# Reordered MLP operand preparation on the Vector and Scalar engines, with the last square of the MLP norm deferred

A Trainium2 kernel in raw Bass, reviewed for correctness before it was run.

## The reference

~~~python
import math
import jax, jax.numpy as jnp
from jax import lax
import numpy as np
D_MODEL = 1024
BATCH = 1
SEQ = 256
DEPTH = 2
DEC_BATCH = 1
DEC_SEQ = 512
PAST_LEN = 128
N_MEM = 256
HY_WIDTH = 512
HY_CONV = 3
HY_EMB = 33
HY_BANDS = (HY_EMB - 1) // 2
HY_ORDER = 64
HY_DECAY_TARGET = 1e-2
HY_FAST_PCT = 0.3
HY_SLOW_PCT = 1.5
SSM_WIDTH = 512
SSM_HEAD_DIM = 64
SSM_HEADS = SSM_WIDTH // SSM_HEAD_DIM
SSM_GROUPS = 2
SSM_STATE = 128
SSM_CONV = 5
SSM_CHUNK = 128
BC_WIDTH = SSM_GROUPS * SSM_STATE
XBC_WIDTH = SSM_WIDTH + 2 * BC_WIDTH
MIX_WIDTH = HY_WIDTH + SSM_WIDTH
IN_WIDTH = 3 * HY_WIDTH + SSM_WIDTH + XBC_WIDTH + 2 * SSM_HEADS
XA_HEADS = 4
XA_HEAD_DIM = D_MODEL // XA_HEADS
D_FF = 4 * D_MODEL
EPS = 1e-5
kernel_name = "hyena_ssd_parallel_encoder"
f32 = jnp.float32
def rmsnorm(x, w):
    xf = x.astype(f32)
    y = xf * lax.rsqrt(jnp.mean(xf * xf, axis=-1, keepdims=True) + EPS) * w.astype(f32)
    return y.astype(x.dtype)
def centred_dwconv(x, w, b):
    K = w.shape[0]
    pad = K // 2
    L = x.shape[1]
    xp = jnp.pad(x, ((0, 0), (pad, pad), (0, 0)))
    return sum(xp[:, k:k + L] * w[k] for k in range(K)) + b
def hyena_filters(L, fw1, fb1, fw2, fb2, fw3, fb3, freq):
    t = jnp.linspace(0.0, 1.0, L, dtype=f32)[:, None]
    w = (2.0 * math.pi / L) * jnp.arange(L, dtype=f32)[:, None]
    f = jnp.linspace(1e-4, HY_BANDS - 1, HY_BANDS, dtype=f32)[None, :]
    feats = jnp.concatenate([t, jnp.cos(f * w), -jnp.sin(f * w)], axis=-1)
    fr = freq.astype(f32)
    h = jnp.sin(fr * (feats @ fw1.astype(f32) + fb1.astype(f32)))
    h = jnp.sin(fr * (h @ fw2.astype(f32) + fb2.astype(f32)))
    h = (h @ fw3.astype(f32) + fb3.astype(f32)).reshape(L, 2, HY_WIDTH)
    max_decay = math.log(HY_DECAY_TARGET) / HY_FAST_PCT
    min_decay = math.log(HY_DECAY_TARGET) / HY_SLOW_PCT
    deltas = jnp.abs(jnp.linspace(min_decay, max_decay, HY_WIDTH, dtype=f32))
    h = h * jnp.exp(-t * deltas)[:, None, :]
    return h[:, 0], h[:, 1]
def bidir_long_conv(u, h_fwd, h_bwd):
    L = u.shape[1]
    k = jnp.concatenate([h_fwd, jnp.zeros((1, h_fwd.shape[1]), f32), h_bwd[:0:-1]], axis=0)
    kf = jnp.fft.rfft(k, n=2 * L, axis=0)
    uf = jnp.fft.rfft(u.astype(f32), n=2 * L, axis=1)
    return jnp.fft.irfft(uf * kf[None], n=2 * L, axis=1)[:, :L]
def segsum_exp(a):
    q = a.shape[-1]
    cs = jnp.cumsum(a, axis=-1)
    diff = cs[..., :, None] - cs[..., None, :]
    mask = jnp.tril(jnp.ones((q, q), dtype=bool))
    return jnp.where(mask, jnp.exp(jnp.where(mask, diff, 0.0)), 0.0)
def ssd_scan(x, dt, A, B, C):
    b, l, h, p = x.shape
    g, n = B.shape[2], B.shape[3]
    r = h // g
    q = SSM_CHUNK
    c = l // q
    xd = (x.astype(f32) * dt[..., None]).reshape(b, c, q, g, r, p)
    dA = (dt * A.astype(f32)).reshape(b, c, q, g, r).transpose(0, 3, 4, 1, 2)
    Bc = B.astype(f32).reshape(b, c, q, g, n)
    Cc = C.astype(f32).reshape(b, c, q, g, n)
    a_cs = jnp.cumsum(dA, axis=-1)
    Lmat = segsum_exp(dA)
    cb = jnp.einsum("bclgn,bcsgn->bgcls", Cc, Bc)
    y_diag = jnp.einsum("bgrcls,bcsgrp->bclgrp", cb[:, :, None] * Lmat, xd)
    decay_states = jnp.exp(a_cs[..., -1:] - a_cs)
    states = jnp.einsum("bcsgn,bgrcs,bcsgrp->bcgrpn", Bc, decay_states, xd)
    chunk_decay = jnp.exp(a_cs[..., -1])
    def step(hstate, inp):
        s, d = inp
        return hstate * d[..., None, None] + s, hstate
    h0 = jnp.zeros((b, g, r, p, n), f32)
    _, prev = lax.scan(step, h0, (jnp.moveaxis(states, 1, 0), jnp.moveaxis(chunk_decay, -1, 0)))
    prev = jnp.moveaxis(prev, 0, 1)
    y_off = jnp.einsum("bclgn,bcgrpn,bgrcl->bclgrp", Cc, prev, jnp.exp(a_cs))
    return (y_diag + y_off).reshape(b, l, h, p)
def hybrid_mixer(u, p, i):
    b, L, _ = u.shape
    proj = u @ p["w_in"][i]
    o1 = 3 * HY_WIDTH
    o2 = o1 + SSM_WIDTH
    o3 = o2 + XBC_WIDTH
    hy = centred_dwconv(proj[..., :o1], p["hy_conv_w"][i], p["hy_conv_b"][i])
    x0, x1, v = jnp.split(hy, 3, axis=-1)
    h_fwd, h_bwd = hyena_filters(L, p["hy_fw1"][i], p["hy_fb1"][i], p["hy_fw2"][i], p["hy_fb2"][i],
                                 p["hy_fw3"][i], p["hy_fb3"][i], p["hy_sin_freq"][i])
    z = (v * x1).astype(f32)
    z = bidir_long_conv(z, h_fwd, h_bwd) + z * p["hy_bias"][i].astype(f32)
    y_hy = rmsnorm(x0.astype(f32) * z, p["hy_norm"][i])
    gate = proj[..., o1:o2]
    xbc = jax.nn.silu(centred_dwconv(proj[..., o2:o3], p["ssm_conv_w"][i], p["ssm_conv_b"][i]))
    xs = xbc[..., :SSM_WIDTH].reshape(b, L, SSM_HEADS, SSM_HEAD_DIM)
    Bm = xbc[..., SSM_WIDTH:SSM_WIDTH + BC_WIDTH].reshape(b, L, SSM_GROUPS, SSM_STATE)
    Cm = xbc[..., SSM_WIDTH + BC_WIDTH:].reshape(b, L, SSM_GROUPS, SSM_STATE)
    dt = jax.nn.softplus(proj[..., o3:].astype(f32).reshape(b, L, 2, SSM_HEADS)
                         + p["ssm_dt_bias"][i].astype(f32))
    A = -jnp.exp(p["ssm_A_log"][i].astype(f32))
    y_f = ssd_scan(xs, dt[:, :, 0], A[0], Bm, Cm)
    y_b = ssd_scan(xs[:, ::-1], dt[:, ::-1, 1], A[1], Bm[:, ::-1], Cm[:, ::-1])[:, ::-1]
    y_ssm = y_f + y_b + xs.astype(f32) * p["ssm_D"][i].astype(f32)[:, None]
    y_ssm = rmsnorm(y_ssm.reshape(b, L, SSM_WIDTH) * jax.nn.silu(gate.astype(f32)), p["ssm_norm"][i])
    y = jnp.concatenate([y_hy, y_ssm], axis=-1).astype(u.dtype)
    return y @ p["w_out"][i]
def memory_cross_attention(u, mem_n, w_q, w_kv, w_o):
    b, L, _ = u.shape
    m = mem_n.shape[1]
    q = (u @ w_q).reshape(b, L, XA_HEADS, XA_HEAD_DIM)
    kv = (mem_n @ w_kv).reshape(b, m, 2, XA_HEADS, XA_HEAD_DIM)
    k, v = kv[:, :, 0], kv[:, :, 1]
    s = jnp.einsum("bqhd,bkhd->bhqk", q.astype(f32), k.astype(f32)) * (XA_HEAD_DIM ** -0.5)
    a = jax.nn.softmax(s, axis=-1)
    o = jnp.einsum("bhqk,bkhd->bqhd", a, v.astype(f32)).reshape(b, L, D_MODEL).astype(u.dtype)
    return o @ w_o
def trunk(x, mem, p):
    for i in range(DEPTH):
        x = x + hybrid_mixer(rmsnorm(x, p["norm_mix"][i]), p, i).astype(x.dtype)
        x = x + memory_cross_attention(rmsnorm(x, p["norm_xattn"][i]), rmsnorm(mem, p["norm_mem"][i]),
                                       p["w_q"][i], p["w_kv"][i], p["w_o"][i]).astype(x.dtype)
        hdn = rmsnorm(x, p["norm_mlp"][i]) @ p["w_up"][i]
        x = x + (jnp.square(jax.nn.relu(hdn)) @ p["w_down"][i]).astype(x.dtype)
    return rmsnorm(x, p["norm_final"])
def setup_inputs(seed: int = 0) -> dict:
    key = jax.random.key(seed)
    ks = iter(jax.random.split(key, 40))
    def nrm(shape, scale):
        return scale * jax.random.normal(next(ks), shape, f32)
    def gain(shape):
        return 1.0 + nrm(shape, 0.02)
    dt0 = jnp.exp(jax.random.uniform(next(ks), (DEPTH, 2, SSM_HEADS), f32, math.log(1e-3), math.log(1e-1)))
    dt_bias = dt0 + jnp.log(-jnp.expm1(-dt0))
    a_log = jnp.log(jax.random.uniform(next(ks), (DEPTH, 2, SSM_HEADS), f32, 1.0, 16.0))
    return {
        "x_prompt": nrm((BATCH, SEQ, D_MODEL), 1.0),
        "x_sample": nrm((DEC_BATCH, DEC_SEQ, D_MODEL), 1.0),
        "mem_prompt": nrm((BATCH, N_MEM, D_MODEL), 1.0),
        "mem_sample": nrm((DEC_BATCH, N_MEM, D_MODEL), 1.0),
        "norm_mix": gain((DEPTH, D_MODEL)),
        "w_in": nrm((DEPTH, D_MODEL, IN_WIDTH), D_MODEL ** -0.5),
        "hy_conv_w": nrm((DEPTH, HY_CONV, 3 * HY_WIDTH), HY_CONV ** -0.5),
        "hy_conv_b": nrm((DEPTH, 3 * HY_WIDTH), 0.02),
        "hy_fw1": nrm((DEPTH, HY_EMB, HY_ORDER), HY_EMB ** -0.5),
        "hy_fb1": nrm((DEPTH, HY_ORDER), 0.02),
        "hy_fw2": nrm((DEPTH, HY_ORDER, HY_ORDER), HY_ORDER ** -0.5),
        "hy_fb2": nrm((DEPTH, HY_ORDER), 0.02),
        "hy_fw3": nrm((DEPTH, HY_ORDER, 2 * HY_WIDTH), HY_ORDER ** -0.5),
        "hy_fb3": nrm((DEPTH, 2 * HY_WIDTH), 0.02),
        "hy_sin_freq": gain((DEPTH, HY_ORDER)),
        "hy_bias": nrm((DEPTH, HY_WIDTH), 0.1),
        "hy_norm": gain((DEPTH, HY_WIDTH)),
        "ssm_conv_w": nrm((DEPTH, SSM_CONV, XBC_WIDTH), SSM_CONV ** -0.5),
        "ssm_conv_b": nrm((DEPTH, XBC_WIDTH), 0.02),
        "ssm_dt_bias": dt_bias,
        "ssm_A_log": a_log,
        "ssm_D": gain((DEPTH, SSM_HEADS)),
        "ssm_norm": gain((DEPTH, SSM_WIDTH)),
        "w_out": nrm((DEPTH, MIX_WIDTH, D_MODEL), MIX_WIDTH ** -0.5),
        "norm_xattn": gain((DEPTH, D_MODEL)),
        "norm_mem": gain((DEPTH, D_MODEL)),
        "w_q": nrm((DEPTH, D_MODEL, D_MODEL), D_MODEL ** -0.5),
        "w_kv": nrm((DEPTH, D_MODEL, 2 * D_MODEL), D_MODEL ** -0.5),
        "w_o": nrm((DEPTH, D_MODEL, D_MODEL), D_MODEL ** -0.5),
        "norm_mlp": gain((DEPTH, D_MODEL)),
        "w_up": nrm((DEPTH, D_MODEL, D_FF), D_MODEL ** -0.5),
        "w_down": nrm((DEPTH, D_FF, D_MODEL), D_FF ** -0.5),
        "norm_final": gain((D_MODEL,)),
    }
def reference(x_prompt, x_sample, mem_prompt, mem_sample, norm_mix, w_in, hy_conv_w, hy_conv_b,
              hy_fw1, hy_fb1, hy_fw2, hy_fb2, hy_fw3, hy_fb3, hy_sin_freq, hy_bias, hy_norm,
              ssm_conv_w, ssm_conv_b, ssm_dt_bias, ssm_A_log, ssm_D, ssm_norm, w_out,
              norm_xattn, norm_mem, w_q, w_kv, w_o, norm_mlp, w_up, w_down, norm_final):
    p = dict(norm_mix=norm_mix, w_in=w_in, hy_conv_w=hy_conv_w, hy_conv_b=hy_conv_b,
             hy_fw1=hy_fw1, hy_fb1=hy_fb1, hy_fw2=hy_fw2, hy_fb2=hy_fb2, hy_fw3=hy_fw3, hy_fb3=hy_fb3,
             hy_sin_freq=hy_sin_freq, hy_bias=hy_bias, hy_norm=hy_norm,
             ssm_conv_w=ssm_conv_w, ssm_conv_b=ssm_conv_b, ssm_dt_bias=ssm_dt_bias, ssm_A_log=ssm_A_log,
             ssm_D=ssm_D, ssm_norm=ssm_norm, w_out=w_out,
             norm_xattn=norm_xattn, norm_mem=norm_mem, w_q=w_q, w_kv=w_kv, w_o=w_o,
             norm_mlp=norm_mlp, w_up=w_up, w_down=w_down, norm_final=norm_final)
    y_prompt = trunk(x_prompt, mem_prompt, p)
    y_sample = trunk(x_sample, mem_sample, p)
    return (y_prompt, y_sample)
_drawn_inputs = setup_inputs
def setup_inputs(seed=0):
    import zlib
    import numpy as np
    out = dict(_drawn_inputs(seed))
    spreads = {}
    factors = {'hy_sin_freq': 3.323,
     'hy_norm': 3.898,
     'ssm_D': 8.0,
     'ssm_norm': 3.972,
     'norm_xattn': 8.0,
     'norm_mem': 8.0,
     'norm_mlp': 2.688,
     'norm_final': 2.743}
    for name, (base, spread) in spreads.items():
        noise = np.random.default_rng([zlib.crc32(name.encode()), seed]).standard_normal(out[name].shape)
        drawn = base * np.exp(spread * noise) if base else spread * noise
        out[name] = __import__('jax').numpy.asarray(drawn.astype(out[name].dtype))
    for name, factor in factors.items():
        out[name] = (out[name] * factor).astype(out[name].dtype)
    return out
~~~

## The kernel before

This version passed the check below.

Parts that the change does not touch are left out, as marked.

~~~python
from contextlib import ExitStack
import numpy as np
import concourse.bass as bass
from concourse import mybir
F32 = mybir.dt.float32
F32R = mybir.dt.float32r
ALU = mybir.AluOpType
ACT = mybir.ActivationFunctionType
AX = mybir.AxisListType
P = 128
DEPTH = 2
D = 1024
KT = D // P
LP, LS = 256, 512
T = LP + LS
TT = T // P
NMEM = 256
M2 = 2 * NMEM
HY = 512
SSM = 512
HEADS = 8
GROUPS = 2
XH = 4
XD = D // XH
QUARTERS = 4
EPS = 1e-5
NEG = -1e30
SEQS = ((0, 2), (2, 6))
SEGS = ((0, LP), (LP, T))
HALVES = ((0, T // 2), (T // 2, T))
AT = 512 - T // 2
C_IN, C_GATE, C_OUT, C_V0, C_K, C_V1, C_O, C_MLP = 0, 20, 24, 32, 36, 44, 48, 56
QUERY = 8
FAST = QUARTERS
CH = C_MLP + 16 * QUARTERS - 8 * FAST
STREAM = CH + QUERY + 8 * FAST
Q_LOADS = C_O // 2
IN_RAW = (QUERY // 2, QUERY // 4)
MLP_LOADS = tuple(C_MLP // 2 + n for n in IN_RAW)
LOADS = tuple(CH // 2 + 2 * FAST + n for n in IN_RAW)
AHEAD = 2
T_IN, T_OUT, T_K, T_O, T_MLP = 0, 20, 28, 36, 44
TILES = T_MLP + 64 - 8 * FAST
HALF_T = T // 2
N_FEAT, N_WIN, N_FWD, N_INV = 0, 1, 4, 8
DFT = N_INV + 3
_off = 0
PAR = {}
# ... lines 49 to 54 left out
NPAR = _off
CONST = {n: i * P for i, n in enumerate(("ident", "upper", "lower", "maskf", "maskb", "ones"))}
# ... lines 57 to 62 left out
NCONST = CONST["eps"] + 1
TWO_PI = 2 * np.pi
PI_PARTS = []
# ... lines 66 to 71 left out
ROUND = 1.5 * 2 ** 23
# ... lines 73 to 79 left out
SCRATCH = 4096
def build_trunk(nc, xT, memT, wstream, dft, fw3, params, consts, yT):
    ctx = ExitStack()
    with ctx:
        def sem(name):
            return ctx.enter_context(nc.semaphore(name))
        oF = SCRATCH + 128
        BASE = oF + 12288
        TB = 4 * KT * T
# ... lines 89 to 102 left out
        X = place("X", [P, KT, T], oX)
# ... lines 104 to 232 left out
        G = [ctx.enter_context(nc.psum_tensor(f"G{i}", [P, 1024], F32)) for i in range(2)]
        M = [ctx.enter_context(nc.psum_tensor(f"M{i}", [P, 1024], F32)) for i in range(2)]
        PS, OUT_BANKS = (G[0], G[1], M[0]), (0, 1, 2, 1, 0, 1, 0, 1)
        MB = [M[0][:, 0:512], M[0][:, 512:1024], M[1][:, 0:512], M[1][:, 512:1024]]
        GB = [G[0][:, 0:512], G[0][:, 512:1024], G[1][:, 0:512], G[1][:, 512:1024]]
# ... lines 238 to 302 left out
        NORMS, ROOTS, COLS = 5, 4, 3
# ... lines 304 to 309 left out
        STEPS = ((0, 2, 3), (1, 5, 4), (0, 3, 4), (1, 4, 3), (0, 4, 5), (1, 3, 2), (0, 0, 1), (1, 1, 0))
        STARTS = (0, 1, 6, 7)
        NS = len(STEPS)
        TILE_ORDER = (0, 1, 4, 5, 2, 3)
        Z_TILES = (((3, 5), (2, 4)), ((3, 5), (2, 4)), ((0,), (1,)), ((1,), (0,)), ((2,), (5,)), ((4,), (3,)))
        K_BANKS, S_BANK, O_BANK = (MB[0], MB[1]), MB[0], MB[1]
        Z_BANKS = ((GB[2], GB[3]), (GB[0], GB[1]))
        Z_PAIRS = [G[i][:, :].rearrange("p (a b) -> p a b", a=2) for i in (1, 0)]
        INV_SAMPLE = MB
        INV_PROMPT = [GB[2 + j // 2][:, (j % 2) * 256:(j % 2) * 256 + 256] for j in range(4)]
        Y_BANKS = (MB[2], MB[3])
        B_BANKS = (MB[0], MB[1], MB[0])
# ... lines 322 to 327 left out
        def _(sp):
# ... lines 329 to 337 left out
            sp.wait_ge(lo_first, 4)
            def chunks(L, first, number, skipped=0):
                with sp.Fori(0, number // AHEAD) as i:
                    for s in range(AHEAD):
# ... lines 342 to 344 left out
            for L in range(DEPTH):
# ... lines 346 to 380 left out
                def query_spare(p):
                    for col in range(2):
                        sp.dma_start(query_quad(p, 1, col), wstream[first + 2 * p + 1][:, col * 512:(col + 1) * 512]).then_inc(
                            raw_b_in[col], 16)
                def query_raw(p, row, freed):
                    sp.wait_ge(q_lo, freed)
                    sp.dma_start(raw[:, row, :], wstream[first + 2 * p + row]).then_inc(raw_in[row], 16)
                sp.wait_ge(psum_free, L * TILES + T_O + 2)
                sp.wait_ge(chunk_used, L * CH + C_O)
# ... lines 390 to 452 left out
        def _(act):
# ... lines 454 to 459 left out
            def high_part(L, c, halves=(0, 1)):
# ... lines 461 to 463 left out
                split(s, L * CH + c, halves)
            def gained(m, ready, dst_hi, gain, sq_n, square_first=False):
                act.wait_ge(*ready)
                if not square_first:
                    act.activation(dst_hi[:, m, :], X[:, m, :], ACT.Copy, scale=gain).then_inc(g_hi, 1)
                act.wait_ge(acc_step, sq_n + 1)
                act.activation(sq[:, 0:T], X[:, m, :], ACT.Square).then_inc(sq_done, 1)
                if square_first:
                    act.activation(dst_hi[:, m, :], X[:, m, :], ACT.Copy, scale=gain).then_inc(g_hi, 1)
# ... lines 473 to 492 left out
            for m in range(KT):
                act.activation(x_sq[:, m, :], X[:, m, :], ACT.Square).then_inc(pre_sq, 1)
            for L in range(DEPTH):
                act.wait_ge(s_par, L * 16 + 16)
# ... lines 497 to 596 left out
                def square_y(t):
                    act.wait_ge(yg_r, L * TT + t + 1)
                    act.activation(gate[:, t, :], ysum[:, t, :], ACT.Square,
                                   accum_out=stat[:, 2, t:t + 1]).then_inc(yg_s, 1)
                    act.wait_ge(yg_s, L * TT + t + 1)
# ... lines 602 to 645 left out
                for n, (a, b) in ((0, SEGS[0]), (4, SEGS[1])):
                    if n:
                        copy_odd(1, q_sample, INV_SAMPLE)
                    for j in range(4):
                        act.wait_ge(yh_r, L * 8 + (n + j + 1))
                        act.activation(yh_sq[j][:, a:b], yf[:, j, a:b], ACT.Square).then_inc(yh_s, 1)
                std(L * COLS + 2)
                for j in range(4):
# ... lines 654 to 656 left out
                for m in range(KT):
                    if m > 1:
                        high_part(L, C_OUT + m)
                    act.wait_ge(psum_free, L * TILES + (T_OUT + m + 3))
                    act.wait_ge(acc_step, L * 24 + m + 1)
                    act.activation(sq[:, 0:T], X[:, m, :], ACT.Square).then_inc(sq_done, 1)
                    act.wait_ge(mem_in[m % 2], L * 64 + 16 * (m // 2 + 1))
                    act.activation(m_hi[:, m, :], mraw[:, m % 2, :], ACT.Copy, scale=par_("g_mem", m)).then_inc(m_hid, 1)
                    if m >= 1:
                        act.wait_ge(mem_s, L * KT + m)
                    act.activation(mem_sq, mraw[:, m % 2, :], ACT.Square).then_inc(mem_q, 1)
                def query_high(j):
                    p, n = divmod(j, 7)
# ... lines 670 to 678 left out
                def query_combine(g, half):
                    n = L * 64 + g * 8
                    b11, _, b21, b22 = q_quads[g // 3]
                    sources = ((b11, 1), (b21, 3), (b22, 4), (t_one, 5), (t_two, 6), (t_three, 7))
                    for i in range(3 * half, 3 * half + 3):
                        src, ready = sources[i]
                        act.wait_ge(c_src, n + ready)
                        act.activation(q_combos[i][0][:, g, :], src[:, 0:HALF_T], ACT.Copy).then_inc(c_hi, 1)
                for m in range(16):
# ... lines 688 to 736 left out
                for s in range(2):
                    act.wait_ge(raw_in[s], 16 * (L * LOADS[s] + Q_LOADS + IN_RAW[s] + 1))
                    for h in range(2):
                        part = slice(h * 512, (h + 1) * 512)
                        act.activation(wlo[:, s, part], raw[:, s, part], ACT.Copy, scale=-1.0).then_inc(neg_done, 1)
                        act.activation(whi[:, s, part], raw[:, s, part], ACT.Copy).then_inc(hi_done, 1)
                for h in range(XH):
                    for i in range(3):
                        act.wait_ge(p_t, L * 12 + (3 * h + i + 1))
                        if h >= 2 and i == 0:
                            act.wait_ge(o_mm, L * 8 + 2 * (h - 1))
                        act.activation(probT[h % 2][:, :, i * 256:(i + 1) * 256],
                                       tr_bank(i).rearrange("p (k t) -> p k t", k=2), ACT.Copy).then_inc(p_tc, 1)
                    if h + 1 < XH:
                        exps(h + 1)
                    for i in range(2):
                        act.wait_ge(o_mm, L * 8 + (2 * h + i + 1))
                        act.activation(B_hi[:, 2 * h + i, :], G[i][:, 256:1024], ACT.Copy).then_inc(o_hi, 1)
                def combine(m):
                    g, i = divmod(m, 2)
                    n = L * 64 + 32 + g * 8
                    for c, ready in (((0, 1), (3, 3)), ((5, 6), (4, 7), (1, 4), (2, 5), (6, 8)))[i]:
                        act.wait_ge(c_src, n + ready)
                        src = b12_b11 if c == 3 else plain[c][:, g, :]
                        act.activation(combos[c][0][:, g, :], src, ACT.Copy).then_inc(c_hi, 1)
                def arrival(q, p):
                    if p % 2 == 0:
                        return raw_in, [L * n + k + 6 * q + p // 2 for n, k in zip(LOADS, MLP_LOADS)]
                    return raw_b_in, [(L * FAST + q) * 2 + 2 * (L + 1) + p // 2] * 2
                def pair_neg(q, p, i):
                    arrived, k = arrival(q, p)
                    row, col = ((0, 0), (0, 1), (1, 1))[i]
                    act.wait_ge(arrived[row], 16 * (k[row] + 1))
                    act.activation(w_low[i][:, :], quad(p, row, col), ACT.Copy, scale=-1.0).then_inc(u_neg[i], 1)
                def weight_high(q, j):
                    U, (p, n) = (L * FAST + q) * 4, divmod(j, 7)
                    s, part = part_of(j)
                    arrived, k = arrival(q, p)
                    U += p
                    if n == 6:
                        act.wait_ge(arrived[1], 16 * (k[1] + 1))
                    if n in (1, 2, 3, 5):
                        act.wait_ge(u_s, 4 * (U + 4 * (L + 1)) + (2, 1, 3, None, 4)[n - 1])
                    src = quad(p, *((0, 0), (1, 0), (0, 0), (0, 0), (0, 1), (0, 0), (1, 1))[n])
                    act.activation(whi[:, s, part], src, ACT.Copy).then_inc(u_hi, 1)
                def square(m):
                    act.wait_ge(psum_free, L * TILES + (T_O + m + 3))
                    act.wait_ge(acc_step, L * 24 + (8 + m) + 1)
                    act.activation(sq[:, 0:T], X[:, m, :], ACT.Square).then_inc(sq_done, 1)
                act.preload_act_table(ACT.Sqrt)
                for m in range(6):
                    high_part(L, C_O + m)
                    combine(m)
                    square(m)
                pair_neg(0, 0, 0)
                pair_neg(0, 0, 1)
                act.wait_ge(half_used, L * CH + C_O + 7)
                weight_high(0, 0)
                combine(6)
                square(6)
                act.wait_ge(chunk_used, L * CH + C_O + 7)
                weight_high(0, 1)
                pair_neg(0, 0, 2)
                act.wait_ge(half_used, L * CH + C_O + 8)
                weight_high(0, 2)
                act.wait_ge(chunk_used, L * CH + C_O + 8)
                weight_high(0, 3)
                combine(7)
                square(7)
                def fast_up(q):
                    U0 = (L * FAST + q) * 4
                    for i in range(28):
# ... lines 809 to 826 left out
                        if n == 4:
                            act.activation(h_buf[1], bank[0][:, 0:HALF_T], ACT.Relu).then_inc(u_c11, 1)
                            act.wait_ge(u_c11, U + 4 * (L + 1) + 1)
                            act.activation(h_buf[1], h_buf[1], ACT.Square).then_inc(u_sq, 1)
                            act.wait_ge(u_sq, U + 1)
                        if n >= 3:
                            k, half, buf, ready = ((1, 1, 0, 1), (0, 0, 1, None), (0, 1, 0, 2), (1, 0, 1, 3))[n - 3]
                            if ready is not None:
                                act.wait_ge(u_h, 3 * U + ready)
                            act.activation(B_hi[:, 2 * (i // 7) + k, half * HALF_T:(half + 1) * HALF_T], h_buf[buf],
                                           ACT.Copy).then_inc(u_hh, 1)
                def mlp_down(q):
                    c = L * CH + C_MLP + 8 * q
                    for m in range(8):
                        s = m % 2
                        last = q == QUARTERS - 1
                        if last and L == DEPTH - 1:
# ... lines 844 to 846 left out
                            act.wait_ge(psum_free, L * TILES + (TILES - 8 + m + 3))
                            act.wait_ge(acc_step, L * 24 + (16 + m) + 1)
                            act.activation(sq[:, 0:T], X[:, m, :], ACT.Square).then_inc(sq_done, 1)
                            continue
                        if last and m == 7:
# ... lines 852 to 854 left out
                        if m < 6 or last:
                            first = MLP_LOADS[s] + 6 * q + 2
                            act.wait_ge(raw_in[s], 16 * (L * LOADS[s] + first + (m + 2) // 2 + 1))
                            split(s, c + m, (1,) if last and m == 7 else (0, 1))
                        else:
# ... lines 860 to 913 left out
        def _(pe):
# ... lines 915 to 919 left out
            def half_in(c, s, h):
# ... lines 921 to 923 left out
                else:
                    pe.wait_ge(lo_in[s][h], c * 8 - 8 * s)
            def tile(c, slot, t, tp, src, ready=None, hook=None, cols=HALVES, ks=(0, KT), hook_at=None, aside=False, only=None):
                if ks[0] == 0:
                    pe.wait_ge(psum_free, t + 1)
                for k in range(*ks):
                    if k in (0, 4):
                        half_in(c, slot, k // 4)
                    if hook is not None and k in (hook_at or (4,)):
                        hook()
                    if ready is not None and ready[0] is u_hl:
                        pe.wait_ge(u_hl, ready[1] + k // 2 * 4 + 3 + k % 2)
                    elif ready is not None:
                        pe.wait_ge(ready[0], ready[1] + (k + 1))
                    w_hi, w_lo = (w[:, slot, k * P:(k + 1) * P] for w in (whi, wlo))
                    if aside:
# ... lines 940 to 969 left out
            for L in range(DEPTH):
                def project(j, ready=None, hook=None, hook_at=None):
                    tile(L * CH + j, j % 2, L * TILES + j, j % 2, xa, ready, hook, hook_at=hook_at)
                def hidden(i):
                    if i == 1:
# ... lines 975 to 986 left out
                def mixer_stat():
                    if next(steps) == 0:
                        pe.wait_ge(s_cst, 32)
                        pe.wait_ge(acc_step, L * 24 + 1)
                        stat_sum()
                    else:
# ... lines 993 to 1223 left out
                inverse_sample(3, itab[:, 1, 512:1024])
                def out_tile(m, ks, ready=None, hook=None, hook_at=None, only=None):
                    t = L * TILES + (T_OUT + (m if m > 2 else min(m, 1)))
                    tile(L * CH + (C_OUT + m), m % 2, t, OUT_BANKS[m], xa, ready, hook, HALVES, ks, hook_at, m == 2,
                         only)
                steps_out = iter((0, 1))
# ... lines 1230 to 1268 left out
                def query_sum():
                    pe.wait_ge(v_ev, L * 8 + 4)
                    pe.wait_ge(acc_step, L * 24 + 9)
                    stat_rows()
                for j in range(8):
# ... lines 1274 to 1352 left out
                def mlp_sum():
                    pe.wait_ge(acc_step, L * 24 + 17)
                    pe.wait_ge(u_c, L * FAST * 12 + 13)
                    stat_rows()
# ... lines 1357 to 1360 left out
                def fast_up(q):
                    U0 = (L * FAST + q) * 4
                    for p in range(4):
                        U, bank = U0 + p, (GB, MB)[p % 2]
                        V = U + 4 * (L + 1)
                        for n, (src, b) in enumerate(((B11, 0), (T1, 1), (T3, 3), (T2, 2), (B21, 0), (B22, 1), (T4, 3))):
                            j = 7 * p + n
                            s, part = part_of(j)
# ... lines 1369 to 1396 left out
                for q in range(QUARTERS):
                    fast_up(q)
                    down(q)
            pe.wait_ge(acc_step, DEPTH * 24)
            stat_sum()
            pe.wait_ge(sq_done, DEPTH * 24)
            stat_sum(TT, sq, MB[1])
            stat_bcast(DEPTH * COLS + 1, rcol)
        @block.vector
        def _(dve):
            ch = Chain(dve, v_step)
            link = ch.link
            tt, ts, stt = dve.tensor_tensor, dve.tensor_scalar, dve.scalar_tensor_tensor
            def f(ap):
                return ap.bitcast(F32)
            def variance(value, cols=TT, scale=1.0 / D, bank=MB[0]):
                dve.wait_ge(st_sum, value)
                ts(stat[:, 0, 0:cols], bank[:, 0:cols], scale, EPS, ALU.mult, ALU.add).then_inc(st_var, 1)
            def over_root(n, spreads):
                dve.wait_ge(st_std, n)
                dve.reciprocal(rbc[:, :], rbc[:, :]).then_inc(st_rbc, 1)
                dve.wait_ge(st_rbc, spreads)
            def one_over(root, value, r, cols=TT):
                dve.wait_ge(st_std, root)
                dve.reciprocal(r[:, 0:cols], stat[:, 1, 0:cols]).then_inc(st_rc, 1)
                dve.wait_ge(st_rc, value)
            def spread(value, dst, src=M[1][:, 256:1024]):
                dve.tensor_copy(dst[:, 0:src.shape[1]], src).then_inc(st_rbc, 1)
                dve.wait_ge(st_rbc, value)
            def add_square(n, m):
                dve.wait_ge(sq_done, n + 1)
                if m == 0:
                    dve.tensor_copy(acc[:, 0:T], sq[:, 0:T]).then_inc(acc_step, 1)
                else:
                    tt(acc[:, 0:T], acc[:, 0:T], sq[:, 0:T], ALU.add).then_inc(acc_step, 1)
                dve.wait_ge(acc_step, n + 2)
            def residual(c, t, tp, m, scaled=False, dst=None, gain=None, ready=None, n_hi=None, n_sq=None, square_first=False):
                dve.wait_ge(chunk_used, c + 1)
                dve.wait_ge(psum_free, t + 2)
                out = PS[tp][:, AT:AT + T]
                if scaled:
                    link(tt(scaled_out[:, :], out, rbc[:, :], ALU.mult))
                    out = scaled_out[:, :]
                tt(X[:, m, :], X[:, m, :], out, ALU.add).then_inc(psum_free, 1)
                if dst is None:
                    return
                dve.wait_ge(psum_free, t + 3)
                if square_first:
                    add_square(n_sq, m)
                dve.wait_ge(g_hi, n_hi + 1)
                stt(out=dst[1][:, m, :], in0=X[:, m, :], scalar=gain, in1=f(dst[0][:, m, :]),
                    op0=ALU.mult, op1=ALU.subtract).then_inc(ready, 1)
                if not square_first:
                    add_square(n_sq, m)
            dve.memset(stat[:, 0, :], 0.0).then_inc(psum_free, 1)
            dve.memset(stat[:, 1, :], 0.0).then_inc(psum_free, 1)
# ... lines 1453 to 1466 left out
            for m in range(1, KT):
# ... lines 1468 to 1471 left out
                else:
                    ins.then_inc(acc_step, 1)
                    dve.wait_ge(acc_step, 1)
            dve.wait_ge(s_cst, 32)
            for L in range(DEPTH):
# ... lines 1477 to 1484 left out
                def conv(j, i, taps, w, bias, dst, unpadded=None):
# ... lines 1486 to 1489 left out
                    dve.wait_ge(psum_free, L * TILES + (j + 3))
                    n, first = T + 2, 2 - taps // 2
                    link(ts(dst[:, 0:n], p[:, first:first + n], w(0), bias, ALU.mult, ALU.add))
                    for k in range(1, taps):
                        if unpadded is not None and k == taps - 1:
                            for (a, b), gap in ((SEGS[0], 0), (SEGS[1], 2)):
                                link(stt(out=unpadded[:, a:b], in0=p[:, first + k + a + gap:first + k + b + gap], scalar=w(k),
                                         in1=dst[:, a + gap:b + gap], op0=ALU.mult, op1=ALU.add))
                            continue
                        ins = stt(out=dst[:, 0:n], in0=p[:, first + k:first + k + n], scalar=w(k), in1=dst[:, 0:n],
                                  op0=ALU.mult, op1=ALU.add)
                        if k < taps - 1 or j >= 8:
# ... lines 1502 to 1505 left out
                def filter_args(i):
                    dve.wait_ge(f_mm, L * 8 + i)
                    a, n = acc[0:64, 0:T], sq[0:64, 0:T]
                    link(ts(a, M[1][0:64, 256:1024], par_(f"fb{i}", 0, 1, 64), par_("freq", 0, 1, 64), ALU.add, ALU.mult))
                    link(ts(n, a, 1.0 / TWO_PI, ROUND, ALU.mult, ALU.add))
# ... lines 1511 to 1672 left out
                for i, t in enumerate((2, 3, 4, 5, 0, 1)):
# ... lines 1674 to 1683 left out
                    elif t in (1, 4):
                        link(ins)
                        first = (0, 2)[t // 4]
                        ins = dve.tensor_copy(hp(first, 1)[0:1, :], hp(t, 1)[0:1, :])
                    ins.then_inc(f_h, 1)
                    dve.wait_ge(gate_ev, L * TT + (i + 1))
# ... lines 1690 to 1703 left out
                tt(hp(4, 0)[0:1, :], hp(4, 0)[0:1, :], hp(2, 0)[0:1, :], ALU.add).then_inc(fold_h, 1)
                tt(sq[:, 0:HY], hp(2, 0), hp(3, 0), ALU.add).then_inc(alt_r, 1)
                link(fold(2))
                link(dve.tensor_copy(lag_row, hp(1, 0)[0:1, :]))
# ... lines 1708 to 1768 left out
                for m in range(KT):
                    if m >= 2:
                        residual(L * CH + (C_OUT + m), L * TILES + (T_OUT + m), OUT_BANKS[m], m)
                    add_square(L * 24 + m, m)
                    dve.wait_ge(mem_q, L * KT + (m + 1))
                    if m == 0:
# ... lines 1775 to 1785 left out
                def query_sources(g):
# ... lines 1787 to 1789 left out
                    if g == 3:
                        dve.wait_ge(chunk_used, L * CH + C_V1 + 1)
                    quads = b11, b12, b21, b22 = q_quads[g // 3]
                    for i, dst in enumerate(quads):
                        kt, cols = g + 4 * (i // 2), slice(i % 2 * HALF_T, (i % 2 + 1) * HALF_T)
                        stt(out=dst[:, :], in0=X[:, kt, cols], scalar=par_("g_xa", kt), in1=rbc[:, cols],
                            op0=ALU.mult, op1=ALU.mult).then_inc(c_src, 1)
                    b11, b12, b21, b22 = (b[:, :] for b in quads)
                    four = q_four[g][:, :] if g < 3 else t_four
                    dve.wait_ge(c_src, n + 4)
                    tt(t_one, b12, b11, ALU.subtract).then_inc(c_src, 1)
                    dve.wait_ge(c_src, n + 5)
                    tt(t_two, b22, t_one, ALU.subtract).then_inc(c_src, 1)
                    tt(t_three, b22, b12, ALU.subtract).then_inc(c_src, 1)
                    dve.wait_ge(c_src, n + 6)
                    tt(four, b21, t_two, ALU.subtract).then_inc(c_src, 1)
                def query_combine(g, half):
                    k = L * 56 + g * 6
                    b11, _, b21, b22 = (b[:, :] for b in q_quads[g // 3])
                    for i in range(3 * half, 3 * half + 3):
                        src = (b11, b21, b22, t_one, t_two, t_three)[i]
                        dve.wait_ge(c_hi, k + i + 1)
                        tt(q_combos[i][1][:, g, :], src, f(q_combos[i][0][:, g, :]), ALU.subtract).then_inc(c_lo, 1)
                def query_low(j):
                    p, n = divmod(j, 7)
                    Q, V = L * 4 + p, L * 20 + p
# ... lines 1816 to 1896 left out
                for h in range(XH):
                    if h + 1 < XH:
                        softmax(h + 1)
                    for i in range(2):
                        dve.wait_ge(o_hi, L * 8 + (2 * h + i + 1))
                        tt(B_lo[:, 2 * h + i, :], G[i][:, 256:1024], f(B_hi[:, 2 * h + i, :]), ALU.subtract).then_inc(o_lo, 1)
                def source(dst, m, half):
                    part = slice(half * HALF_T, (half + 1) * HALF_T)
                    stt(out=dst, in0=X[:, m, part], scalar=par_("g_mlp", m), in1=rbc[:, part],
                        op0=ALU.mult, op1=ALU.mult).then_inc(c_src, 1)
                def even_sources(m):
                    g = m // 2
                    n = L * 64 + 32 + g * 8
                    source(plain[0][:, g, :], m, 0)
                    source(b12, m, 1)
                    dve.wait_ge(c_src, n + 2)
                    tt(b12_b11, b12, plain[0][:, g, :], ALU.subtract).then_inc(c_src, 1)
                def odd_sources(m):
                    g = m // 2
                    n = L * 64 + 32 + g * 8
                    b21, b22, t2, t3, t4 = (plain[i][:, g, :] for i in (1, 2, 4, 5, 6))
                    source(b21, m, 0)
                    source(b22, m, 1)
                    dve.wait_ge(c_src, n + 5)
                    tt(t3, b22, b12, ALU.subtract).then_inc(c_src, 1)
                    tt(t2, b22, b12_b11, ALU.subtract).then_inc(c_src, 1)
                    dve.wait_ge(c_src, n + 7)
                    tt(t4, b21, t2, ALU.subtract).then_inc(c_src, 1)
                def lows(m):
                    g, i = divmod(m, 2)
                    k = L * 56 + 28 + g * 7 + 2 * i
                    for n, c in enumerate(((0, 3), (5, 4, 1, 2, 6))[i]):
                        dve.wait_ge(c_hi, k + n + 1)
                        src = b12_b11 if c == 3 else plain[c][:, g, :]
                        tt(combos[c][1][:, g, :], src, f(combos[c][0][:, g, :]), ALU.subtract).then_inc(c_lo, 1)
                def weight_low(q, j):
                    U, (p, n) = (L * FAST + q) * 4, divmod(j, 7)
                    V = U + 4 * (L + 1) + p
                    s, part = part_of(j)
                    a11, a12, a21, a22 = (quad(p, i, k) for i in range(2) for k in range(2))
                    if n == 1:
                        arrived, k = (raw_in, L * LOADS[1] + MLP_LOADS[1] + 6 * q + p // 2) if p % 2 == 0 else \
                            (raw_b_in, (L * FAST + q) * 2 + 2 * (L + 1) + p // 2)
                        dve.wait_ge(u_neg[0], U + p + 1)
                        dve.wait_ge(u_hi, 7 * V + 1)
                        dve.wait_ge(arrived[1], 16 * (k + 1))
                        tt(a11, a11, a21, ALU.subtract).then_inc(u_s, 1)
                        dve.wait_ge(u_s, 4 * V + 1)
                        tt(a21, a21, a22, ALU.add).then_inc(u_s, 1)
                    if n in (1, 2, 3, 5):
                        dve.wait_ge(u_hi, 7 * V + n + 1)
                        src = a21 if n == 1 else a11
                        tt(wlo[:, s, part], src, f(whi[:, s, part]), ALU.subtract).then_inc(u_dlo, 1)
                    if n == 2:
                        dve.wait_ge(u_dlo, 4 * (U + p) + 2)
                        tt(a11, a22, a11, ALU.subtract).then_inc(u_s, 1)
                    if n == 4:
                        dve.wait_ge(u_dlo, 4 * (U + p) + 3)
                        tt(a11, a12, a11, ALU.subtract).then_inc(u_s, 1)
                for m in range(KT):
                    if m == 7:
                        weight_low(0, 1)
                        weight_low(0, 2)
                    residual(L * CH + (C_O + m), L * TILES + (T_O + m), m % 2 if m else 2, m)
                    dve.wait_ge(psum_free, L * TILES + (T_O + m + 3))
                    (even_sources, odd_sources)[m % 2](m)
                    if m == 7:
                        weight_low(0, 3)
                    lows(m)
                    add_square(L * 24 + (8 + m), m)
                def fast_up(q):
                    U0 = (L * FAST + q) * 4
                    for i in range(28):
                        U, n = U0 + i // 7, i % 7
                        V = U + 4 * (L + 1)
                        bank = (GB, MB)[i // 7 % 2]
                        def hidden(h):
                            dve.wait_ge(u_c, 3 * U + h + 1)
                            buf = h_buf[h // 3]
                            stt(out=buf, in0=buf, scalar=0.0, in1=buf, op0=ALU.max, op1=ALU.mult).then_inc(u_h, 1)
                        def hidden_low(k, half, buf, order):
                            dve.wait_ge(u_hh, 4 * U + order + 1)
                            where = (slice(None), 2 * (i // 7) + k, slice(half * HALF_T, (half + 1) * HALF_T))
                            tt(B_lo[where], h_buf[buf], f(B_hi[where]), ALU.subtract).then_inc(u_hl, 1)
                        if n in (2, 3, 5, 6):
                            dve.wait_ge(u_mm, 7 * (U0 + 4 * (L + 1)) + i + 1)
                        if n == 2:
                            dve.wait_ge(u_p5, V + 1)
                            tt(v_sum, p_five, bank[3][:, 0:HALF_T], ALU.add).then_inc(u_v, 1)
                        if n == 3:
                            tt(p_one, p_one, bank[2][:, 0:HALF_T], ALU.add).then_inc(u_u1, 1)
# ... lines 1988 to 1992 left out
                        if n == 5:
                            dve.wait_ge(u_hl, 4 * U + 1)
                            tt(h_buf[0], p_one, bank[1][:, 0:HALF_T], ALU.add).then_inc(u_c, 1)
                            hidden(2)
                        if n == 6:
                            dve.wait_ge(u_hl, 4 * U + 2)
                            tt(h_buf[1], p_one, bank[3][:, 0:HALF_T], ALU.add).then_inc(u_c, 1)
                            hidden(3)
                        if i < 24:
                            weight_low(q, i + 4)
                        if n >= 3:
                            hidden_low(*((1, 1, 0, 0), (0, 0, 1, 1), (0, 1, 0, 2), (1, 0, 1, 3))[n - 3])
                def correction():
                    dve.wait_ge(st_sum, L * NORMS + 5)
                    link(ts(scaled_out[:, :], M[1][:, 256:1024], 1.0 / D, EPS, ALU.mult, ALU.add))
                    link(tt(scaled_out[:, :], scaled_out[:, :], rbc[:, :], ALU.mult))
                    link(tt(scaled_out[:, :], scaled_out[:, :], rbc[:, :], ALU.mult))
                    link(dve.reciprocal(rbc[:, :], scaled_out[:, :]))
                def mlp_down(q):
                    c, t = L * CH + C_MLP + 8 * q, L * TILES + T_MLP + 8 * q
                    if q == 0:
                        correction()
                    for m in range(8):
                        if q < QUARTERS - 1 and m == 6:
                            weight_low(q + 1, 0)
                        if q < QUARTERS - 1 and m == 7:
                            weight_low(q + 1, 1)
                            weight_low(q + 1, 2)
                        if q == QUARTERS - 1 and L == DEPTH - 1:
                            residual(c + m, t + m, m % 2, m, True)
                            if m < KT - 1:
                                add_square(L * 24 + 16 + m, m)
                        elif q == QUARTERS - 1:
                            residual(c + m, t + m, m % 2, m, True, xa, par_("g_next", m), xg_mix,
                                     L * 8 + (8 + m), L * 24 + (16 + m), m == 7)
                        else:
                            residual(c + m, t + m, m % 2, m, True)
                    if q < QUARTERS - 1:
                        weight_low(q + 1, 3)
                for q in range(QUARTERS):
                    fast_up(q)
                    mlp_down(q)
            dve.wait_ge(st_sum, DEPTH * NORMS + 1)
# ... lines 2036 to 2127 left out
def folded(k, length):
# ... lines 2129 to 2133 left out
    if length == LP and k[0] % 2 == 0:
        first = np.zeros((P, P))
        first[0] = (1 - cos_half[0]) / 2
        cos[0], sin[0] = (1 + cos_half[0]) / 2, 0
        return [cos, first, sin]
    if k[0] % 2:
        cos[0], sin[0] = 0.5, sin_half[0] / 2
# ... lines 2141 to 2149 left out
def dft_stream():
# ... lines 2151 to 2154 left out
    for length, t0 in ((LP, 0), (LS, 2)):
# ... lines 2156 to 2167 left out
        win[0] /= 2
        for n, lags in enumerate(lag_tiles(length)):
            windows[t0 + n] = win[lags]
    for n, t in enumerate((2, 3, 4, 5, 0, 1)):
        chunks[N_WIN + n // 2, :, (n % 2) * HY:(n % 2 + 1) * HY] = windows[t]
    for length in (LS, LP):
# ... lines 2174 to 2215 left out
def kernel(**inputs):
# ... lines 2217 to 2229 left out
    args = [nc.dram_tensor(n, a.shape, F32, kind="ExternalInput").ap() for n, a in arrays.items()]
    yT = nc.dram_tensor("yT", (D, T), F32, kind="ExternalOutput").ap()
# ... lines 2232 to 2236 left out
~~~

## The change

The change shortens the path from the attention output projection to the first MLP products. For odd row blocks it builds b22, t3 and t2 first and makes the low parts of t3 and t2 at once. Only then does it build b21 and t4, so the operands that the tensor engine wants first are ready earlier. The eighth square of the MLP norm goes to `scaled_out`, and its addition to `acc` moves behind the first `fast_up`, because the sum is needed only there.

~~~diff
--- before.py
+++ after.py
@@ -754,9 +754,9 @@
                         act.activation(B_hi[:, 2 * h + i, :], G[i][:, 256:1024], ACT.Copy).then_inc(o_hi, 1)
                 def combine(m):
                     g, i = divmod(m, 2)
                     n = L * 64 + 32 + g * 8
-                    for c, ready in (((0, 1), (3, 3)), ((5, 6), (4, 7), (1, 4), (2, 5), (6, 8)))[i]:
+                    for c, ready in (((0, 1), (3, 3)), ((5, 5), (4, 6), (1, 7), (2, 4), (6, 8)))[i]:
                         act.wait_ge(c_src, n + ready)
                         src = b12_b11 if c == 3 else plain[c][:, g, :]
                         act.activation(combos[c][0][:, g, :], src, ACT.Copy).then_inc(c_hi, 1)
                 def arrival(q, p):
@@ -780,10 +780,11 @@
                     src = quad(p, *((0, 0), (1, 0), (0, 0), (0, 0), (0, 1), (0, 0), (1, 1))[n])
                     act.activation(whi[:, s, part], src, ACT.Copy).then_inc(u_hi, 1)
                 def square(m):
                     act.wait_ge(psum_free, L * TILES + (T_O + m + 3))
-                    act.wait_ge(acc_step, L * 24 + (8 + m) + 1)
-                    act.activation(sq[:, 0:T], X[:, m, :], ACT.Square).then_inc(sq_done, 1)
+                    if m < 7:
+                        act.wait_ge(acc_step, L * 24 + (8 + m) + 1)
+                    act.activation(sq[:, 0:T] if m < 7 else scaled_out[:, :], X[:, m, :], ACT.Square).then_inc(sq_done, 1)
                 act.preload_act_table(ACT.Sqrt)
                 for m in range(6):
                     high_part(L, C_O + m)
                     combine(m)
@@ -1422,9 +1423,9 @@
                 dve.wait_ge(st_rc, value)
             def spread(value, dst, src=M[1][:, 256:1024]):
                 dve.tensor_copy(dst[:, 0:src.shape[1]], src).then_inc(st_rbc, 1)
                 dve.wait_ge(st_rbc, value)
-            def add_square(n, m):
+            def add_square(n, m, sq=sq):
                 dve.wait_ge(sq_done, n + 1)
                 if m == 0:
                     dve.tensor_copy(acc[:, 0:T], sq[:, 0:T]).then_inc(acc_step, 1)
                 else:
@@ -1914,19 +1915,24 @@
                 def odd_sources(m):
                     g = m // 2
                     n = L * 64 + 32 + g * 8
                     b21, b22, t2, t3, t4 = (plain[i][:, g, :] for i in (1, 2, 4, 5, 6))
-                    source(b21, m, 0)
                     source(b22, m, 1)
-                    dve.wait_ge(c_src, n + 5)
+                    dve.wait_ge(c_src, n + 4)
                     tt(t3, b22, b12, ALU.subtract).then_inc(c_src, 1)
                     tt(t2, b22, b12_b11, ALU.subtract).then_inc(c_src, 1)
+                    lows(m, 0, 2)
+                    if m == 7:
+                        weight_low(0, 3)
+                    source(b21, m, 0)
                     dve.wait_ge(c_src, n + 7)
                     tt(t4, b21, t2, ALU.subtract).then_inc(c_src, 1)
-                def lows(m):
+                    lows(m, 2, 5)
+                def lows(m, first, behind):
                     g, i = divmod(m, 2)
                     k = L * 56 + 28 + g * 7 + 2 * i
-                    for n, c in enumerate(((0, 3), (5, 4, 1, 2, 6))[i]):
+                    for n in range(first, behind):
+                        c = ((0, 3), (5, 4, 1, 2, 6))[i][n]
                         dve.wait_ge(c_hi, k + n + 1)
                         src = b12_b11 if c == 3 else plain[c][:, g, :]
                         tt(combos[c][1][:, g, :], src, f(combos[c][0][:, g, :]), ALU.subtract).then_inc(c_lo, 1)
                 def weight_low(q, j):
@@ -1959,12 +1965,12 @@
                         weight_low(0, 2)
                     residual(L * CH + (C_O + m), L * TILES + (T_O + m), m % 2 if m else 2, m)
                     dve.wait_ge(psum_free, L * TILES + (T_O + m + 3))
                     (even_sources, odd_sources)[m % 2](m)
-                    if m == 7:
-                        weight_low(0, 3)
-                    lows(m)
-                    add_square(L * 24 + (8 + m), m)
+                    if m % 2 == 0:
+                        lows(m, 0, 2)
+                    if m < 7:
+                        add_square(L * 24 + (8 + m), m)
                 def fast_up(q):
                     U0 = (L * FAST + q) * 4
                     for i in range(28):
                         U, n = U0 + i // 7, i % 7
@@ -2010,8 +2016,9 @@
                     link(dve.reciprocal(rbc[:, :], scaled_out[:, :]))
                 def mlp_down(q):
                     c, t = L * CH + C_MLP + 8 * q, L * TILES + T_MLP + 8 * q
                     if q == 0:
+                        add_square(L * 24 + 15, 7, scaled_out)
                         correction()
                     for m in range(8):
                         if q < QUARTERS - 1 and m == 6:
                             weight_low(q + 1, 0)
~~~

## The check

The check is the build for the chip, then a run in the instruction-level simulator with its race detector on. The run must end, and the outputs must be finite and agree with the reference within bounds. The ways it can end:

A. it passes
B. a data race: two accesses to the same memory (SBUF, PSUM or DRAM) that nothing orders, a PSUM bank conflict among them
C. a semaphore race: a wait that different increments can meet, or an increment or clear that is not ordered with a wait and can change what the wait sees
D. deadlock or hang: instructions wait on each other for ever, whether the build finds the cycle, the simulator stops, or the run times out
E. NaN or inf turns up in an output or on the way
F. wrong values: finite, but they differ from the reference by more than the check allows
G. a read of memory that was never written or still holds another tile's data, or an access out of bounds
H. the build refuses the kernel: no space, an operand or instruction that the hardware rules do not allow, or a check of the builder such as low-precision accumulation
I. the chip stops the program with an error

## The review, before the run

**Counts on `c_src`.** The odd block now increments in the order b22 (n+4), t3 (n+5), t2 (n+6), b21 (n+7), t4 (n+8). The ACT list `((5, 5), (4, 6), (1, 7), (2, 4), (6, 8))` matches each entry. DVE waits n+4 before t3 and n+7 before t4. The total stays at 8 per g, so the L*64 bases hold.

**Counts on `c_hi` and `c_lo`.** `lows(m, 0, 2)` and `lows(m, 2, 5)` together keep the order 5, 4, 1, 2, 6 with `k + n + 1`. Even blocks still do (0, 3). Waits of PE on `c_lo` see the same sequence.

**Deadlock at m = 7.** DVE waits inside `odd_sources` for ACT's `combine(7)`. ACT first runs `weight_high(0, 3)`, which needs `u_s` 4V+3 from `weight_low(0, 2)`, issued before `residual(7)`. No cycle. `weight_low` and `lows` are closures that are bound before the first call.

**Deferred square.** ACT's `sq_done` reaches L*24+16, and `add_square(L * 24 + 15, 7, scaled_out)` waits for exactly that. It then raises `acc_step` to L*24+17, which `mlp_sum` awaits. `mlp_sum` also waits for `u_c` at L*FAST*12+13. DVE can reach `add_square` without any later PE work, and `correction()` follows it. `acc` already had to survive `fast_up(0)`.

**`scaled_out`.** ACT writes it after a `psum_free` wait that covers the previous layer's DVE uses. DVE reads it after `sq_done`, and `correction()` overwrites it after the `acc_step` wait. Its placement is not shown, so an overlap with the `fast_up` buffers cannot be excluded. No visible line suggests one.

**Lifetime of t2, the place that deserves the least trust.** t2 is `plain[4][:, g, :]`. The new order is `tt(t2, b22, b12_b11, ...)`, then `lows(m, 0, 2)`, then `tt(t4, b21, t2, ALU.subtract)`. The second trip of `lows` has c = 4 and writes `combos[4][1][:, g, :]` from `plain[4]` and its high part. This is safe only if `plain[4]` and `combos[4][1]` are different memory.

The placement is left out, so the budget has to decide. The Trainium skill's SBUF page gives 224 KiB (229,376 bytes) per partition. Live while these operands are built:
- X takes 24,576 bytes.
- B_hi and B_lo take 49,152 bytes, as input of the output projection and later as hidden activations.
- Seven combos, high and low, of 4 × 384 × 4 = 6,144 bytes each take 86,016.
- whi and wlo take 16,384 and raw takes 8,192.

That is 184,320, leaving 45,056. The odd-pair weight buffer, the three `w_low` tiles, rbc, acc, sq, `scaled_out`, b12, b12_b11, constants, parameters and the 4,096-byte scratch take most of it. Six separate plain arrays need 36,864 more, which does not fit.

The code points the same way. `plain` is indexed by g although it is temporary, while b12 is a single buffer. c = 3 alone has a separate source, `b12_b11`, which must outlive its own low part because t2 reads it in the next block. So `plain[c]` is very probably the fp32 view of `combos[c][1]`, and `lows` works in place.

In the old order the `lows` call of an odd block came after t4, so t2 was dead by then. Now t4 becomes b21 − (t2 − hi(t2)), that is b21 minus a small rounding residue. The T4 product is wrong for all four g in both layers. It enters the hidden activations, then relu squared, and the error is large and finite. c = 5 is harmless, since t3 has no later reader.

The overwrite and the t4 read are both on DVE, with the `c_src` n+7 wait on a later DVE instruction between them. A race report is therefore less likely than wrong numbers.

**Numerics otherwise.** The same sums are formed, and no dtype or PSUM bank use changes.

Chances: A 0.17, B 0.07, C 0.01, D 0.03, E 0.01, F 0.68, G 0.01, H 0.01, I 0.01.

Forecast: F

## The result

The version read memory that it had not written, or went out of bounds.

~~~text
RuntimeError: Attempt to read data for sbuf tensor mlp_plain4_186 (id: 143) accessed memory that's potentially conflicting with
  - mlp_lo4_177 (line 95, 
~~~

## The repair

A later version passed the same check. Against the failing version:

~~~diff
--- before.py
+++ after.py
@@ -1914,25 +1914,25 @@
                     tt(b12_b11, b12, plain[0][:, g, :], ALU.subtract).then_inc(c_src, 1)
                 def odd_sources(m):
                     g = m // 2
                     n = L * 64 + 32 + g * 8
                     b21, b22, t2, t3, t4 = (plain[i][:, g, :] for i in (1, 2, 4, 5, 6))
                     source(b22, m, 1)
                     dve.wait_ge(c_src, n + 4)
                     tt(t3, b22, b12, ALU.subtract).then_inc(c_src, 1)
                     tt(t2, b22, b12_b11, ALU.subtract).then_inc(c_src, 1)
-                    lows(m, 0, 2)
+                    lows(m, 0, 1)
                     if m == 7:
                         weight_low(0, 3)
                     source(b21, m, 0)
                     dve.wait_ge(c_src, n + 7)
                     tt(t4, b21, t2, ALU.subtract).then_inc(c_src, 1)
-                    lows(m, 2, 5)
+                    lows(m, 1, 5)
                 def lows(m, first, behind):
                     g, i = divmod(m, 2)
                     k = L * 56 + 28 + g * 7 + 2 * i
                     for n in range(first, behind):
                         c = ((0, 3), (5, 4, 1, 2, 6))[i][n]
                         dve.wait_ge(c_hi, k + n + 1)
                         src = b12_b11 if c == 3 else plain[c][:, g, :]
                         tt(combos[c][1][:, g, :], src, f(combos[c][0][:, g, :]), ALU.subtract).then_inc(c_lo, 1)
                 def weight_low(q, j):
~~~

## Which parts matter

Each of these was run through the same check:

- only the part of the repair at lines 1923 to 1923 (from `lows(m, 0, 2)`) of the failing version: read memory that it had not written, or went out of bounds ("RuntimeError: Attempt to read data for sbuf tensor mlp_lo4_177 (id: 134) accessed memory that's potentially conflicting with /   - mlp_plain4_186 (line 95, ")
- only the part of the repair at lines 1929 to 1929 (from `lows(m, 2, 5)`) of the failing version: read memory that it had not written, or went out of bounds, as before

## Why

**The fault.** In `odd_sources` the changed order is: `tt(t2, b22, b12_b11, ALU.subtract)`, then `lows(m, 0, 2)`, then `source(b21, m, 0)`, then `tt(t4, b21, t2, ALU.subtract)`. Here t2 is `plain[4][:, g, :]`. The order of c for an odd block is `(5, 4, 1, 2, 6)`, so `lows(m, 0, 2)` does c = 5 and then c = 4. The trip for c = 4 reads `plain[4][:, g, :]` and writes `combos[4][1][:, g, :]`. After that, t4 reads `plain[4]` again.

The message names the two tensors: a read of `mlp_plain4_186` touched memory "potentially conflicting with" `mlp_lo4_177`. Two named SBUF tensors therefore share memory. By name and index they are `plain[4]` and `combos[4][1]`. The low part is meant to be written over its own source, which works only if that source has no later reader.

In code order the first possible case is m = 1, g = 0, in layer 0:
- DVE writes t2 into `plain[4][:, 0, :]`.
- ACT copies it into `combos[4][0]` after `c_src` n+6.
- DVE waits for `c_hi` k+2, reads t2 a last legitimate time, and writes the low part over it.
- DVE writes b21, waits for `c_src` n+7, and issues t4. That read goes through `plain[4]`, but the bytes now belong to `mlp_lo4`, and the simulator refuses it.

The version before the change built t4 before it called `lows` for that odd block, so t2 was already dead.

**The repair.** `lows(m, 0, 1)` makes only the low part of t3 (c = 5) early. `lows(m, 1, 5)` makes 4, 1, 2 and 6 after t4. The `c_hi` and `c_lo` order is unchanged. This cures the fault: the overwrite of t2 now follows its last reader. t3 may stay early because nothing visible reads `plain[5]` after its low part.

The runs of parts show that both lines are needed:
- With only the first line, the calls are `lows(m, 0, 1)` and `lows(m, 2, 5)`, and n = 1 is skipped. The low part for c = 4 is never made. The message is mirrored: a read of `mlp_lo4_177` finds bytes of `mlp_plain4_186`.
- With only the second line, `lows(m, 0, 2)` still overwrites t2 before t4, and the check fails as before. Its `lows(m, 1, 5)` would also repeat c = 4.

**Not involved.** All the rest of the change stays in the passing version:
- the new ready values in ACT's `combine`;
- the reordering of b22, t3, t2 and b21;
- the earlier `weight_low(0, 3)`;
- the eighth square in `scaled_out`;
- the deferred `add_square(L * 24 + 15, 7, scaled_out)`.

**Not settled.** The message is cut off and names neither the instruction nor the trip. The t4 read at m = 1 follows from code order. The offsets of the two tensors are not printed, so exact coincidence is inferred. The reader in the first partial run lies in code left out above.

## On a chip

The fault would do harm on a chip, by silent wrong values: t4 would be b21 minus the low part of t2 instead of b21 minus t2, in every odd block, and that goes into the MLP products. This rests on the code's order on one in-order engine and on the overlap that the tool message reports, taken as exact; nothing above shows the chip refusing such a read, and this was not run on one.

## The review in hindsight

The review found the cause but chose F. It named t2's lifetime as the weakest place, spelled out that `lows(m, 0, 2)` writes `combos[4][1]` before t4 reads `plain[4]`, and inferred that the two share memory. It also saw that c = 5 is harmless, which is exactly what the repair keeps.

The step that went wrong is "So `plain[c]` is very probably the fp32 view of `combos[c][1]`". A view of one tensor would give wrong values with no complaint, hence 0.68 for F and 0.01 for G. It did not weigh the other form of overlap: two separate tensors placed at overlapping offsets. The printed line `place("X", [P, KT, T], oX)` shows that this kernel names tensors and gives them offsets by hand. With two handles over the same bytes, the simulator here refuses t4's read through the one that was overwritten, before any output can be compared. That possibility alone should have moved much of F's weight to G.

The space sum supports sharing of some kind, but it does not say which tensors share. The better evidence was the second argument: c = 3 alone has its own source, `b12_b11`, which must outlive its low part.

## What to carry to other kernels

When a change moves a step earlier, list every later reader of each buffer that the step overwrites, including buffers that share bytes under another name. Here t3 could give up its storage early and t2 could not, because t4 still read t2. When two separately placed tensors overlap, expect the simulator to refuse a stale read like t4's, by a Vector instruction through the overwritten tensor, before any wrong value reaches an output. When a list is processed in two index ranges, change both bounds together, since moving one skips or repeats an entry.
